# A change to a kernel

A Trainium2 kernel in raw Bass. Each change is traced through the code before it is run; then its result is given, and at the end why.

## The inputs

From the reference program:

~~~python
D_MODEL = 2048
BATCH = 1
SEQ = 512
DEPTH = 1
DEC_BATCH = 8
DEC_SEQ = 4
PAST_LEN = 4096
PAGE_SIZE = 128
HEAD = 128
D_MIX = D_MODEL
D_A = D_MIX // 4
D_B = D_MIX // 4
D_C = D_MIX - D_A - D_B
H_A = D_A // HEAD
DQ_A = HEAD // 2
DV_A = HEAD
H_B = D_B // HEAD
DH_B = HEAD
CMP_BLOCK = 64
N_SEL = 16
WINDOW = 512
H_C = D_C // HEAD
DQK_C = HEAD // 2
DV_C = HEAD
CONV_W = 4
MLSTM_CHUNK = 64
Q_BLOCK = 128
EPS = 1e-6
IN_WIDTHS = (
    H_A * 2 * DQ_A, H_A * 2 * DQ_A, D_A, D_A,
    D_B, 6 * DH_B, 3 * H_B, D_B,
    2 * H_C * DQK_C, D_C, 2 * H_C, D_C, D_C,
)
N_IN = sum(IN_WIDTHS)
kernel_name = 'hybrid_diffattn_nsa_mlstm_step'
_drawn_inputs = setup_inputs
def setup_inputs(seed: int = 0) -> dict:
    key = jax.random.key(seed)
    ks = jax.random.split(key, 32)
    n_pages = PAST_LEN // PAGE_SIZE
    used = DEC_BATCH * n_pages
    n_pool = used + max(1, used // 4)
    win_buf = min(WINDOW, PAST_LEN)
    nrm = jax.random.normal
    inp = {}
    inp['x_prompt'] = nrm(ks[0], (BATCH, SEQ, D_MODEL), jnp.float32)
    inp['x_sample'] = nrm(ks[1], (DEC_BATCH, DEC_SEQ, D_MODEL), jnp.float32)
    inp['cache_a_kv'] = nrm(ks[2], (DEPTH, n_pool, PAGE_SIZE, 2, H_A, HEAD), jnp.float32)
    inp['cache_b_kv'] = nrm(ks[3], (DEPTH, n_pool, PAGE_SIZE, 4, DH_B), jnp.float32)
    inp['state_b_win'] = nrm(ks[4], (DEPTH, DEC_BATCH, win_buf, 2, DH_B), jnp.float32)
    inp['state_c_conv'] = nrm(ks[5], (DEPTH, DEC_BATCH, CONV_W - 1, 2 * H_C * DQK_C), jnp.float32)
    inp['state_c_C'] = 0.1 * nrm(ks[6], (DEPTH, DEC_BATCH, H_C, DV_C, DQK_C), jnp.float32)
    inp['state_c_n'] = 0.1 * nrm(ks[7], (DEPTH, DEC_BATCH, H_C, DQK_C), jnp.float32)
    inp['state_c_m'] = nrm(ks[8], (DEPTH, DEC_BATCH, H_C), jnp.float32)
    perm = jax.random.permutation(ks[9], n_pool)
    inp['page_table'] = perm[:used].reshape(DEC_BATCH, n_pages).astype(jnp.int32)
    inp['norm_g'] = 1.0 + 0.02 * nrm(ks[10], (DEPTH, D_MODEL), jnp.float32)
    inp['w_in'] = nrm(ks[11], (DEPTH, D_MODEL, N_IN), jnp.float32) * D_MODEL ** -0.5
    inp['w_out'] = nrm(ks[12], (DEPTH, D_MIX, D_MODEL), jnp.float32) * D_MIX ** -0.5
    inp['a_qk_g'] = 1.0 + 0.02 * nrm(ks[13], (DEPTH, 2, DQ_A), jnp.float32)
    inp['a_lambda'] = 0.1 * nrm(ks[14], (DEPTH, 4, DQ_A), jnp.float32)
    inp['a_out_g'] = 1.0 + 0.02 * nrm(ks[15], (DEPTH, DV_A), jnp.float32)
    inp['b_qk_g'] = 1.0 + 0.02 * nrm(ks[16], (DEPTH, 4, DH_B), jnp.float32)
    inp['b_cmp_w'] = (1.0 + 0.1 * nrm(ks[17], (DEPTH, 2, CMP_BLOCK), jnp.float32)) / CMP_BLOCK
    inp['c_conv_w'] = nrm(ks[18], (DEPTH, CONV_W, 2 * H_C * DQK_C), jnp.float32) * CONV_W ** -0.5
    inp['c_conv_b'] = 0.02 * nrm(ks[19], (DEPTH, 2 * H_C * DQK_C), jnp.float32)
    gate_noise = 0.1 * nrm(ks[20], (DEPTH, 2, H_C), jnp.float32)
    inp['c_gate_b'] = gate_noise + jnp.array([0.0, 3.0], jnp.float32)[None, :, None]
    inp['c_out_g'] = 1.0 + 0.02 * nrm(ks[21], (DEPTH, DV_C), jnp.float32)
    return inp
def setup_inputs(seed=0):
    import zlib
    import numpy as np
    out = dict(_drawn_inputs(seed))
    spreads = {}
    factors = {'cache_b_kv': 6.674,
     'a_qk_g': 3.63,
     'a_out_g': 8.0,
     'b_qk_g': 4.117,
     'b_cmp_w': 8.0,
     'c_out_g': 8.0}
    for name, (base, spread) in spreads.items():
        noise = np.random.default_rng([zlib.crc32(name.encode()), seed]).standard_normal(out[name].shape)
        drawn = base * np.exp(spread * noise) if base else spread * noise
        out[name] = __import__('jax').numpy.asarray(drawn.astype(out[name].dtype))
    for name, factor in factors.items():
        out[name] = (out[name] * factor).astype(out[name].dtype)
    return out
~~~

## The kernel

This version passes the check below. Parts that the changes do not touch are left out, as marked.

~~~python
from contextlib import ExitStack
import concourse.bass as bass
from concourse import mybir
F32 = mybir.dt.float32
I32 = mybir.dt.int32
F32R = mybir.dt.float32r
ACT = mybir.ActivationFunctionType
ALU = mybir.AluOpType
AX_X = mybir.AxisListType.X
P = 128
D = 2048
KC = D // P
SEQ = 512
DB, DT = 8, 4
# ... lines 15 to 20 left out
HA, HB, HC = 4, 4, 8
# ... lines 22 to 33 left out
RING, EARLY = 4, 2
SLAB = 512
# ... lines 36 to 68 left out
    def sem(self, name):
        self.used.append(self.nc.alloc_semaphore(f"{self.name}_{name}"))
        return self.used[-1]
# ... lines 72 to 75 left out
        self.eng, self.sem, self.n = eng, sem, 0
# ... lines 77 to 80 left out
class Projection:
    PC, RING, NP = 2, 4, KC // 2
    SLOTS = len(SLABS) * NP
    POOLED = [g if g <= 40 else 40 + (g - 40) // 2 if g <= 48 else 44 + (g - 48) * 20 // 16 for g in range(8 * DB + 1)]
    def __init__(self, nc, d, k, s):
        self.nc, self.d, self.k = nc, d, k
        PC, RING = self.PC, self.RING
# ... lines 88 to 116 left out
        self.wv = d.w_in.rearrange("(c p) n -> p c n", p=P)
# ... lines 118 to 176 left out
    def split_high(self, act, g):
# ... lines 178 to 181 left out
        act.activation(self.whi[:, g % self.RING, :, 0:n], self.w[:, g % self.RING, :, 0:n],
                       ACT.Copy).then_inc(self.whi_ready, 1)
    def act_slot(self, act, g):
# ... lines 185 to 188 left out
        if g < 8 * DB and g % 2:
            for q in range(self.POOLED[g - 1], self.POOLED[g + 1]):
                if q % 8 == 7:
                    act.wait_ge(self.pages_used, q + 1)
                    act.activation(self.k.pkv[:, q // 8, :], self.ps[7][:, 0:HEAD], ACT.Copy).then_inc(self.pooled_out, 1)
# ... lines 194 to 436 left out
def project(nc, d, k, a, end):
    with Stage(nc, "px") as s:
# ... lines 439 to 457 left out
        tp = [a.ps[4 + i][:, :].rearrange("p (c r) -> p c r", c=4) for i in range(4)]
# ... lines 459 to 465 left out
        with nc.Block() as block:
# ... lines 467 to 485 left out
            def _(pool):
                pool.memset(k.ident[:], 0.0).then_inc(made, 1)
# ... lines 488 to 507 left out
            def _(act):
                load_x(act, 1)
                load_x(act, 3)
                for n, (t, q) in enumerate(parts):
                    if t < PT:
                        act.wait_ge(xg_ready, n + 1)
                        act.activation(a.xhi[:, 4 * q:4 * q + 4, P * t:P * t + P], xg[:, n % 3, :, :],
                                       ACT.Copy).then_inc(xhi_ready, 1)
# ... lines 516 to 582 left out
class SampleBlocks:
# ... lines 584 to 648 left out
    def pe(self, pe):
# ... lines 650 to 664 left out
        pe.transpose(bank[0:NBLK, 256:256 + P], self.pd[:], k.ident[:]).then_inc(self.pd_turned, 1)
# ... lines 666 to 683 left out
    def act_begin(self, act):
        k = self.k
        for a, v in ((0, self.kc), (1, self.vc)):
            act.activation(v, k.pkv[64 * a:64 * a + 64, :, :], ACT.Copy).then_inc(self.drained, 1)
# ... lines 688 to 714 left out
    def dve(self, dve, row_copied, sample_turns):
# ... lines 716 to 758 left out
        for i in range(4):
            part = slice(32 * i, 32 * i + 16)
# ... lines 761 to 763 left out
class PromptBlocks:
# ... lines 765 to 792 left out
    def pe(self, pe, all_turned):
# ... lines 794 to 806 left out
        pe.transpose(cx[:, 256:288], self.kc[:], k.ident[0:32, 0:32]).then_inc(self.turned, 1)
# ... lines 808 to 816 left out
    def act(self, act):
# ... lines 818 to 821 left out
        act.activation(self.kc[:], cx[0:32, 0:HEAD], ACT.Copy).then_inc(self.drained, 1)
        act.activation(k.vcp[:], cx[32:64, 0:HEAD], ACT.Copy).then_inc(self.drained, 1)
# ... lines 824 to 873 left out
def load_group(nc, d, k, sp, m, a, b, wait=None):
# ... lines 875 to 885 left out
def decode_masks(pool, k, zeroed, made):
# ... lines 887 to 911 left out
    for c in range(2):
        pool.affine_select(out=v, in_=v, compare_op=ALU.not_equal, fill=1.0, base=-4 * c,
                           pattern=[[-32, HA], [-1, 4]], channel_multiplier=1).then_inc(made, 1)
# ... lines 915 to 933 left out
def prompt_attend(nc, d, k, out):
# ... lines 935 to 942 left out
    with Stage(nc, "pa") as s:
# ... lines 944 to 952 left out
        tp = s.ps("tp", [P, 4, P])
# ... lines 954 to 982 left out
        NA = [sum(1 for v in pvs[:i] if v[2] == 0) for i in range(NPV + 1)]
# ... lines 984 to 989 left out
        with nc.Block() as block:
            @block.sync
            def _(sp):
                for t in TURNS:
                    r0, rows = TILES[t]
                    for x, (c0, c1) in enumerate(((0, T_AV), (T_BQ, TW))):
                        sp.dma_start(tile(t)[0:rows, row_col(c0):row_col(c0) + c1 - c0],
                                     d.proj[r0:r0 + rows, c0:c1]).then_inc(rows_loaded[2 * t + x], 16)
# ... lines 998 to 1025 left out
            def _(pool):
# ... lines 1027 to 1033 left out
                pool.tensor_copy(one[:], k.ident[:]).then_inc(made, 1)
# ... lines 1035 to 1122 left out
            def _(act):
# ... lines 1124 to 1132 left out
                def copy_rows(t):
                    r0, rows = TILES[t]
                    for q in range(NQ):
                        n, m = NQ * TURNS.index(t) + q, min(4, XCH - 4 * q)
                        act.wait_ge(row_turned, n + 1)
                        act.activation(k.turned(q, m, t),
                                       row_banks[n % 2][:, :].rearrange("p (c r) -> p c r", c=4)[:, 0:m, 0:rows],
                                       ACT.Copy).then_inc(row_copied, 1)
# ... lines 1141 to 1221 left out
class LateTiles:
# ... lines 1223 to 1230 left out
        self.scores, self.tp, self.po = banks
# ... lines 1232 to 1251 left out
    def steps(self):
        end = PT + self.NU
        for at in range(2 * end + 5):
            x, odd = divmod(at, 2)
# ... lines 1256 to 1268 left out
    def pe(self, pe):
# ... lines 1270 to 1278 left out
        def turn(j):
            kind, i = self.jobs[j]
            if kind == "blocks":
                if j:
                    pe.wait_ge(self.copied, j)
                for h in range(HB):
                    last = pe.transpose(self.tp[0:8, h, :], k.pc[:, HB * i + h, :], k.ident[:])
# ... lines 1286 to 1295 left out
            for b in range(t + 1):
                last = pe.transpose(self.tp[:, b, :], src[:, P * b:P * b + P], k.ident[:])
# ... lines 1298 to 1325 left out
    def act(self, act):
# ... lines 1327 to 1338 left out
        def copy(j):
# ... lines 1340 to 1343 left out
            if kind == "blocks":
                act.activation(self.pcT[:], self.tp[0:8, :, :], ACT.Copy).then_inc(self.copied, 1)
                return
            t = self.pvs[i][1]
            act.activation(self.wT[:, 0:t + 1, :], self.tp[:, 0:t + 1, :], ACT.Copy).then_inc(self.copied, 1)
# ... lines 1349 to 1404 left out
def decode_attend(nc, d, k, out):
    NG = PAGES // 4
    ORDER = [("page", 0), ("page", 1), ("win", 0), ("page", 2), ("page", 3), ("new", 0), ("page", 4),
             ("page", 5), ("page", 6), ("page", 7)]
    G = len(ORDER)
    steps = [(b, what, p) for b in range(DB) for what, p in ORDER]
    N = len(steps)
    NA, NB_ = NG + 1, NG + 3
    NC = NA + NB_
    S0, W0 = NA, NA + NG + 1
# ... lines 1415 to 1420 left out
    a_of = {n: a for a, n in enumerate(a_steps)}
# ... lines 1422 to 1428 left out
    tp_at = {job: i for i, job in enumerate(tp_order)}
    with Stage(nc, "da") as s:
# ... lines 1431 to 1439 left out
        pT = s.sb("pT", [P, 2, 4, HA, 8])
        pTb = s.sb("pTb", [P, 2, 2, 4, 16])
        nm = s.sb("nm", [P, 2, NC])
        l = s.sb("l", [P, 2, NC])
        wt = s.sb("wt", [P, 2, NC])
        st = s.sb("st", [P, 4])
        mm, ll, oa, os_ = out.mm, out.ll, out.oa, out.os
        ob = s.sb("ob", [P, 2, NC, HEAD])
# ... lines 1448 to 1451 left out
        tp = [s.ps(f"tp{i}", [P, 4, P]) for i in range(2)]
# ... lines 1453 to 1456 left out
        gs, gt, go = s.ps("gs", [P, 512]), s.ps("gt", [P, 4, P]), s.ps("go", [P, 4, HEAD])
        guest = LateTiles(nc, d, k, s, (gs, gt, go))
# ... lines 1459 to 1476 left out
        pb_copied = s.sem("pb_copied")
        summed = s.sem("summed")
        o_copied = s.sem("o_copied")
        centred = s.sem("centred")
# ... lines 1481 to 1486 stand in the diff
        with nc.Block() as block:
            @block.sync
            def _(sp):
                for n, (b, what, p) in enumerate(steps):
# ... lines 1491 to 1497 left out
                    elif what == "win":
# ... lines 1499 to 1516 left out
            def _(pe):
                def bank_free(job):
# ... lines 1519 to 1525 left out
                    elif jobs[n][x] % 2 == 0:
# ... lines 1527 to 1529 left out
                def turn(n, x):
                    b, what, p = steps[n]
                    j = jobs[n][x]
                    if what == "page" and j in (0, HA):
# ... lines 1534 to 1539 left out
                    for c in range(4):
                        src = (pw[:, c, 0:HEAD] if what == "win" else
                               pa[(b * NG + p) % RING][:, c, HEAD * j:HEAD * j + HEAD] if j < HA else
                               pb[(b * NG + p) % RING][:, c, 0:HEAD])
                        last = pe.transpose(bank[:, c, :], src, k.ident[:])
                    last.then_inc(turned, 1)
                def score(n):
# ... lines 1547 to 1549 left out
                    if what != "win":
# ... lines 1551 to 1553 left out
                        for h in range(HA):
# ... lines 1555 to 1562 left out
                    for i in range(4):
                        if what == "new":
                            for x in range(2):
                                last = pe.matmul(sbp[32 * i:32 * i + 32, NS * x:NS * x + NS], k.qb[:, b, :],
                                                 k.keys_s[:, HA + x, :], start=True, stop=True)
                        else:
                            last = pe.matmul(sbp[32 * i:32 * i + 32, 0:P], k.qb[:, b, :],
                                             kT[:, HA, P * i:P * i + P], start=True, stop=True)
                    last.then_inc(scored_b, 1)
                def turn_p(n):
                    b, what, p = steps[n]
                    if what != "win":
# ... lines 1575 to 1578 left out
                        if what == "page":
                            for c in range(4):
                                pe.transpose(pt[:, c, :], e[:, a % 2, P * c:P * c + P], k.ident[:])
                        else:
                            pe.transpose(pt[0:NS, 0, :], e[:, a % 2, 0:NS], k.ident[:])
# ... lines 1584 to 1587 left out
                    if what == "new":
                        pe.transpose(ptb[0:NS, 0:P], eb[:, n % 2, 0:NS], k.ident[:])
                        last = pe.transpose(ptb[0:NS, P:2 * P], eb[:, n % 2, NS:2 * NS], k.ident[:])
                    else:
                        last = pe.transpose(ptb[:, 0:P], eb[:, n % 2, :], k.ident[:])
                    last.then_inc(p_turned, 1)
                def values(n):
# ... lines 1595 to 1599 left out
                    if what == "page":
                        r = (b * NG + p) % RING
                        for c in range(4):
                            for h in range(HA):
# ... lines 1604 to 1608 left out
                    elif what == "win":
# ... lines 1610 to 1612 left out
                    else:
                        for h in range(HA):
# ... lines 1615 to 1625 left out
                for n in range(N + 2):
# ... lines 1627 to 1640 left out
                        next(tiles, None)
                    for x in range(3, own):
                        turn(n, x)
                    if n >= 2:
# ... lines 1645 to 1650 stand in the diff
                    if n >= N or x >= len(jobs[n]) or jobs[n][x] % 2:
                        return
                    at, j = first_turn[n] + x, jobs[n][x]
                    act.wait_ge(turned, at + 1)
                    if n:
                        act.wait_ge(scored_b, n)
                    act.activation(kT[:, j, :].rearrange("p (c n) -> p c n", c=4), tp[tp_at["key", n, x] % 2][:],
                                   ACT.Copy).then_inc(act_copied, 1)
                def softmax(n):
# ... lines 1660 to 1671 left out
                    if what == "new":
                        for x, c in ((0, W0 - 1), (1, W0 + 1)):
                            last = act.activation(eb[:, n % 2, NS * x:NS * x + NS], sb_[:, n % 2, NS * x:NS * x + NS], ACT.Exp,
                                                  bias=nm[:, b % 2, c:c + 1], accum_out=l[:, b % 2, c:c + 1])
                    else:
                        c = S0 + p if what == "page" else W0
# ... lines 1678 to 1680 left out
                def copy_p(n):
# ... lines 1682 to 1685 left out
                    if steps[n][1] == "new":
                        ins = act.activation(pTb[0:NS, n % 2, :, :, :], wide[0:NS, 0:2, :, 0:16], ACT.Copy)
                    else:
                        ins = act.activation(pTb[:, n % 2, 0, :, :], wide[:, 0, :, 0:16], ACT.Copy)
                    ins.then_inc(pb_copied, 1)
                def copy_o(n):
# ... lines 1692 to 1696 left out
                    if what == "page":
                        last = act.activation(ob[:, b % 2, p:S0 + p + 1:S0, :], pair, ACT.Copy)
                    elif what == "win":
                        last = act.activation(ob[:, b % 2, W0, :], po[:, HEAD:2 * HEAD], ACT.Copy)
                    else:
                        act.activation(ob[:, b % 2, NG:S0 + NG + 1:S0, :], pair, ACT.Copy)
                        last = act.activation(ob[:, b % 2, W0 + 1, :], po[:, 2 * HEAD:3 * HEAD], ACT.Copy)
                    last.then_inc(o_copied, 1)
                def weigh_last():
# ... lines 1706 to 1708 left out
                    for c in range(S0, NC):
                        last = act.activation(ob[:, i, c, :], ob[:, i, c, :], ACT.Copy, scale=wt[:, i, c:c + 1])
                    last.then_inc(last_weighed, 1)
# ... lines 1712 to 1736 left out
                        if b == DB - 1:
                            weigh_last()
                    if n >= guest.FROM:
                        next(tiles, None)
# ... lines 1741 to 1746 stand in the diff
            def _(dve):
                step = Chain(dve, dve_step)
                def copy_turn(n, x):
                    if n >= N or x >= len(jobs[n]) or jobs[n][x] % 2 == 0:
# ... lines 1751 to 1757 left out
                def row_max(n):
# ... lines 1759 to 1777 left out
                    elif what == "win":
# ... lines 1779 to 1785 left out
                    if what == "new":
                        ins = dve.tensor_reduce(nm[:, b % 2, W0 - 1:W0 + 2:2], sb_[:, n % 2, 0:2 * NS].rearrange(
                            "p (x n) -> p x n", x=2), AX_X, ALU.max, negate=True)
                    else:
                        c = S0 + p if what == "page" else W0
# ... lines 1791 to 1805 left out
                def finish(b, part):
                    i = b % 2
                    groups = ((0, NA), (S0, W0), (W0, NC))
                    if part == 0:
# ... lines 1810 to 1812 left out
                        for (c0, c1), at in zip(groups, least):
                            last = dve.tensor_reduce(at, nm[:, i, c0:c1], AX_X, ALU.min)
                        step(last)
                        for (c0, c1), at in zip(groups, least):
                            last = dve.tensor_scalar(wt[:, i, c0:c1], nm[:, i, c0:c1], -1.0, at, ALU.mult, ALU.add)
                        last.then_inc(centred, 1)
                    elif part == 1:
# ... lines 1820 to 1822 left out
                        for (c0, c1), at in zip(groups, (st[:, 1:2], ll[:, b:b + 1], ll[:, DB + b:DB + b + 1])):
                            last = dve.tensor_reduce(at, l[:, i, c0:c1], AX_X, ALU.add)
                        step(last)
                        step(dve.reciprocal(st[:, 2:3], st[:, 1:2]))
                        step(dve.tensor_scalar(wt[:, i, 0:NA], wt[:, i, 0:NA], st[:, 2:3], coef[:, 0:1], ALU.mult, ALU.mult))
                    elif part in (2, 3):
                        c0, c1 = ((0, NA), (S0, NC))[part - 2]
# ... lines 1830 to 1840 stand in the diff
                                          ALU.add).then_inc(combined, 1)
                dve.wait_ge(spread, 1)
                dve.tensor_copy(late_a[:].rearrange("p b n -> p (b n)"), sa[:, 0:DB * NS])
                dve.tensor_copy(late_b[0:32, :, :].rearrange("p b n -> p (b n)"), sa[0:32, 0:DB * NS])
                dve.memset(late_b[32:64, :, :], NEG)
# ... lines 1846 to 1855 left out
                for n in range(N + 10):
# ... lines 1857 to 1862 left out
                    part = (n - 3) % G
                    if n >= G + 3 and part < 7 and (n - 3) // G <= DB:
                        finish((n - 3) // G - 1, part)
# ... lines 1866 to 1869 left out
def hosted(nc, host, first, last, guest):
    def beats(part, g):
        for _ in range(4 if g % host.NP < host.NP - 1 else 0):
            next(part, None)
    with nc.Block() as block:
        @block.sync
        def _(sp):
            part = guest.sp(sp)
            for g in range(first, last):
                host.sp_slot(sp, g)
                beats(part, g)
            for _ in part:
# ... lines 1882 to 1889 left out
        def _(act):
            part = guest.act(act)
            for g in range(first, last):
                host.act_slot(act, g)
                beats(part, g)
            for _ in part:
                pass
        @block.vector
        def _(dve):
            part = guest.dve(dve)
            for g in range(first, last):
                host.dve_slot(dve, g)
                beats(part, g)
            for _ in part:
                pass
        @block.tensor
        def _(pe):
            part = guest.pe(pe)
            for g in range(first, last):
                host.pe_slot(pe, g, part)
            for _ in part:
                pass
class Convolve:
# ... lines 1913 to 1948 left out
    def sp(self, sp):
# ... lines 1950 to 1960 left out
        for t, (r0, rows) in enumerate(TILES):
# ... lines 1962 to 1986 left out
    def pe(self, pe):
        k = self.k
        for n, (what, t, h) in enumerate(self.JOBS):
# ... lines 1990 to 1994 left out
            elif what == "old":
# ... lines 1996 to 2001 left out
            for c in range(4):
                col = P * (4 * h + c)
                p0 = 32 if what == "w" else 0
                last = pe.transpose(self.tp(n)[:, c, 0:rows], src[0:rows, col:col + P],
                                    k.ident[p0:p0 + rows, p0:p0 + rows])
# ... lines 2007 to 2009 left out
        for a in range(2):
            pe.wait_ge(self.copied, self.N - 1 + a)
            for t in range(PT):
                last = pe.transpose(self.banks[a][0:HC, P * t:P * t + P], self.gin[:, t, HC * a:HC * a + HC], k.ident[:])
            last.then_inc(self.g_turned, 1)
            yield
        for a in range(2):
            last = pe.transpose(self.banks[2][0:HC, NS * a:NS * a + NS], self.gin[0:NS, 4, HC * a:HC * a + HC],
                                k.ident[0:NS, 0:NS])
# ... lines 2019 to 2022 left out
        for t, (r0, rows) in enumerate(TILES):
# ... lines 2024 to 2028 left out
            for c in range(4):
                last = pe.transpose(self.tp(t)[0:rows, c, :], k.qkT[:, 4 + c, r0:r0 + rows], k.ident[:])
# ... lines 2031 to 2048 left out
    def dve(self, dve):
# ... lines 2050 to 2052 left out
        for n, (what, t, h) in enumerate(self.JOBS):
# ... lines 2054 to 2059 left out
            elif what == "old":
                ins = dve.tensor_copy(self.xs[:, c, :, 0:3], tp[:, :, 0:3 * DB].rearrange("p c (b t) -> p c b t", b=DB))
            elif t < PT:
# ... lines 2063 to 2098 left out
        for x in range(4):
            dve.wait_ge(self.sig_done, x + 1)
            part = k.qkT[:, 2 * x:2 * x + 2, :]
# ... lines 2102 to 2423 left out
class SampleMemory:
# ... lines 2425 to 2454 left out
        self.c0 = s.sb("c0", [P, DB, HC, DC])
# ... lines 2456 to 2495 left out
    def sp(self, sp):
# ... lines 2497 to 2500 left out
        for i in range(DB):
            sp.dma_start(self.c0[:, i, :, :], d.c_C[i].rearrange("h v n -> v h n")).then_inc(self.st_loaded, 16)
# ... lines 2503 to 2518 left out
        for i in range(DB):
            sp.dma_start(d.C_s[i].rearrange("h v n -> v h n"), self.c0[:, i, :, :]).then_inc(self.out_stored, 16)
# ... lines 2521 to 2553 left out
    def pe(self, pe):
# ... lines 2555 to 2575 left out
        pe.transpose(self.bz[0:NS, 160:160 + HC], self.row[:, 3, :], k.ident[0:HC, 0:HC]).then_inc(self.n_turned, 1)
# ... lines 2577 to 2586 left out
        for y in range(2):
# ... lines 2588 to 2593 left out
            pe.matmul(self.bx[:, 0:P], k.ident[:], self.mask[:], start=False, stop=True).then_inc(self.scored, 1)
# ... lines 2595 to 2622 left out
        pe.transpose(self.bz[0:DB, HC:2 * HC], self.mt[:].rearrange("p (b t) -> p b t", b=DB)[:, :, DT - 1],
                     k.ident[0:HC, 0:HC]).then_inc(self.end_turned, 1)
# ... lines 2625 to 2644 left out
    def dve(self, dve):
# ... lines 2646 to 2681 left out
        for i in range(DB):
# ... lines 2683 to 2686 left out
            if i == 1:
                dve.wait_ge(self.cs_exped, 1)
                dve.tensor_tensor(self.diag[:], k.ident[0:HC, 0:HC].unsqueeze(2).broadcast_to([HC, HC, DB]),
# ... lines 2690 to 2729 left out
        for h in range(HC):
            step(dve.tensor_tensor(self.c0[:, :, h, :], self.c0[:, :, h, :], self.csb[:, h, :].unsqueeze(2).broadcast_to(
                [P, DB, DC]), ALU.mult))
            dve.wait_ge(self.updated, h + 1)
            dve.tensor_tensor(self.c0[:, :, h, :], self.c0[:, :, h, :], (self.bx, self.by)[h % 2][:].rearrange(
# ... lines 2735 to 2743 left out
class Output:
    NSL = D // SLAB
    PC = 2
    NP = KC // PC
    SLOTS = NSL * NP
    RING, AHEAD = 4, 2
    TURN = [0, 1, 2, 3, PT]
    LAST = len(TURN) - 1
    LATE = 2 * NP
    Q = SLAB // 4
    def __init__(self, nc, d, k, f):
        self.nc, self.d, self.k, self.f = nc, d, k, f
        k.front = f.sb("front", [P, 2, 5 * 1024])
        k.kT = f.sb("kT", [P, HA + 1, 512])
        k.pw = f.sb("pw", [P, 4, 256])
        k.both = f.sb("both", [P, 4 * HA])
# ... lines 2760 to 2786 left out
        self.wv = d.w_out.rearrange("(c p) n -> p c n", p=P)
# ... lines 2788 to 2801 left out
    def load_w(self, sp, g):
        j, c = divmod(g, self.NP)
        sp.dma_start(self.w[g % self.RING], self.wv[:, self.PC * c:self.PC * c + self.PC, SLAB * j:SLAB * j + SLAB]).then_inc(
            self.w_loaded[g % self.RING], 16)
    def pool_gates(self, pool):
# ... lines 2807 to 2811 left out
        for i, g in enumerate((d.a_out_g, d.c_out_g)):
# ... lines 2813 to 2839 left out
    def square_c(self, act, u, h0, h1, scratch):
# ... lines 2841 to 2843 left out
        for h in range(h0, h1):
            act.activation(self.square_place(act, scratch, rows), self.hc[i][0:rows, HEAD * h:HEAD * h + HEAD], ACT.Square,
                           accum_out=self.ss[0:rows, t, HA + h:HA + h + 1]).then_inc(self.squared, 1)
# ... lines 2847 to 2853 left out
    def root(self, act, u):
        t = self.TURN[u]
        rows = TILES[t][1]
        act.wait_ge(self.squared, (HA + HC) * (u + 1))
        act.activation(self.rooted_of[0:rows, t, :], self.ss[0:rows, t, :], ACT.Sqrt, bias=self.k.eps[0:rows, :],
                       scale=1.0 / HEAD).then_inc(self.rooted, 1)
    def run(self):
        nc, d, k, f = self.nc, self.d, self.k, self.f
        NSL, PC, NP, SLOTS, RING, AHEAD, TURN, LAST, LATE, Q = (
            self.NSL, self.PC, self.NP, self.SLOTS, self.RING, self.AHEAD, self.TURN, self.LAST, self.LATE, self.Q)
# ... lines 2864 to 2867 left out
        with Stage(nc, "ou") as s:
# ... lines 2869 to 2872 left out
            self.w.append(s.sb("w", [P, PC, SLAB])[:])
            w = self.w
            whi = s.sb("whi", [P, NP, PC, SLAB], F32R)
            wlo = s.sb("wlo", [P, NP, PC, SLAB], F32R)
            out = s.sb("out", [P, PT, SLAB])
            wx = [kept[:, x:x + 1024].rearrange("p (c n) -> p c n", c=PC) for x in (0, 2048)]
            ms = kept[:, 1024:1536].rearrange("p (c n) -> p c n", c=KC)
            out4 = kept[:, 1536:2048].rearrange("p (j n) -> p j n", j=NSL)
            oo = kept[0:4 * HA, :].rearrange("p (x b n) -> p x b n", x=3, b=DB)
            joint = k.front[0:2 * DB, 0, 0:512].rearrange("p (x n) -> p x n", x=4)
            small = k.front[0:2 * DB, 0, 512:608].rearrange("p (x n) -> p x n", x=3)
            share = k.front[:, 0, 608:624]
            ps = [s.ps(f"ps{i}", [P, SLAB]) for i in range(5)]
            tp = [s.ps(f"tp{i}", [P, SLAB]) for i in range(3)]
            halves = (tp[1], tp[2], tp[1], tp[2], ps[PT], tp[0])
            wx_loaded = s.sems("wx_loaded", 2)
            x_loaded = s.sems("x_loaded", 5)
            dve_step = s.sem("dve_step")
            mixed = s.sem("mixed")
# ... lines 2892 to 2899 left out
            wx_used = s.sem("wx_used")
# ... lines 2901 to 2906 left out
            j_shared = s.sem("j_shared")
            j_back = s.sem("j_back")
# ... lines 2909 to 2912 left out
            att_stored = s.sem("att_stored")
            with nc.Block() as block:
                @block.sync
                def _(sp):
                    def load_w(g):
                        if RING <= g < LATE + RING:
                            sp.wait_ge(wlo_ready, g - RING + 1)
# ... lines 2920 to 2931 stand in the diff
                    def load_x(j, t):
                        r0, rows = TILES[t]
                        if j:
                            sp.wait_ge(stored[t], 16 * j)
                        sp.dma_start(out[:, t, :], d.x_prompt[r0:r0 + rows, SLAB * j:SLAB * j + SLAB]).then_inc(x_loaded[t], 16)
                    def store(j, t):
                        r0, rows = TILES[t]
                        sp.wait_ge(y_ready[t], j + 1)
                        sp.dma_start(d.y_p[r0:r0 + rows, SLAB * j:SLAB * j + SLAB], out[:, t, :]).then_inc(stored[t], 16)
                    def store_samples(j, many):
                        sp.wait_ge(y_ready[PT], many)
                        for i in range(4):
                            sp.dma_start(d.y_s[:, SLAB * j + Q * i:SLAB * j + Q * i + Q],
                                         out4[NS * i:NS * i + NS, j, :]).then_inc(stored[PT], 16)
                    def store_attended():
# ... lines 2947 to 2949 left out
                        for x in range(3):
                            for h in range(HA):
                                c = 512 * x + HEAD * h
                                sp.dma_start(place[:, :, c:c + HEAD], oo[4 * h:4 * h + 4, x, :, :]).then_inc(att_stored, 16)
# ... lines 2954 to 2965 left out
                    for j in range(1, NSL):
                        for c in range(NP):
# ... lines 2968 to 2970 left out
                            if c == 1:
                                for t in (3,) if j == 1 else range(PT):
                                    store(j - 1, t)
                                for t in (3,) if j == 1 else range(PT):
                                    load_x(j, t)
# ... lines 2976 to 2993 stand in the diff
                    store_samples(1, 4)
                    for t in range(5):
# ... lines 2996 to 3003 stand in the diff
                        j, c = divmod(g, NP)
                        act.wait_ge(w_loaded[g % RING], 16 * (g // RING + 1))
                        if j:
                            act.wait_ge(w_used, g - NP + 1)
                        act.activation(whi[:, c, :, :], w[g % RING], ACT.Copy).then_inc(whi_ready, 1)
                    def high(u, q):
# ... lines 3010 to 3012 left out
                        if t < PT:
                            scale = (gain[:, 0:1], 1.0, gain[:, 1:2], gain[:, 1:2])[q]
                            act.activation(mhi[:, 4 * q:4 * q + 4, P * t:P * t + P],
                                           tp[m % 3][:].rearrange("p (c n) -> p c n", c=4), ACT.Copy,
                                           scale=scale).then_inc(high_ready, 1)
                        else:
                            v = tp[m % 3][:].rearrange("p (c n) -> p c n", n=NS)
                            for c0, c1, scale in ((0, 4, gain[:, 0:1]), (4, 8, 1.0), (8, KC, gain[:, 1:2])):
                                act.activation(ms[:, c0:c1, :], v[:, c0:c1, :], ACT.Copy,
                                               scale=scale).then_inc(ms_ready, 1)
                    def copy_out(x):
                        act.wait_ge(gathered, x + 1)
                        act.activation(oo[:, x // 2, 4 * (x % 2):4 * (x % 2) + 4, :],
                                       halves[x][0:4 * HA, :].rearrange("p (a n) -> p a n", a=4), ACT.Copy).then_inc(out_act, 1)
# ... lines 3027 to 3032 left out
                    self.square_a(act, 1, 0, HA, ps[PT])
                    self.root(act, 1)
                    for u in range(1, PT):
                        if u + 1 < PT:
                            self.square_c(act, u + 1, 0, HC, ps[PT])
                            self.square_a(act, u + 1, 0, HA, ps[PT])
                            self.root(act, u + 1)
                        for q in range(4):
# ... lines 3041 to 3054 stand in the diff
                        if g == LATE + 1:
                            high(LAST, 0)
                @block.vector
                def _(dve):
                    step = Chain(dve, dve_step)
                    def mix_a(u):
# ... lines 3061 to 3066 left out
                        for h in range(HA):
# ... lines 3068 to 3070 left out
                        last.then_inc(mixed, 1)
                    def mix_b(u):
# ... lines 3073 to 3077 left out
                        dve.tensor_tensor(b[0], b[0], zab[i][0:rows, 512:1024], ALU.mult).then_inc(mixed, 1)
                    def mix_c(u, half):
# ... lines 3080 to 3083 left out
                        for h in range(4 * half, 4 * half + 4):
                            v = slice(HEAD * h, HEAD * h + HEAD)
                            last = dve.scalar_tensor_tensor(c[:, v], c[:, v], rn[0:rows, t, HA + h:HA + h + 1],
                                                            zc[i][0:rows, v], ALU.mult, ALU.mult)
                        last.then_inc(mixed, 1)
# ... lines 3089 to 3120 left out
                    def join_maxima():
# ... lines 3122 to 3124 left out
                        dve.tensor_tensor(quarter(joint[:, 0, :]), small[:, 0, :].unsqueeze(1).broadcast_to([2 * DB, 4, 32]),
                                          quarter(tp[0][0:2 * DB, 0:P]), ALU.subtract).then_inc(j_centred, 1)
                    def join_sums():
                        dve.wait_ge(j_exped, 1)
                        step(dve.tensor_tensor(joint[:, 2, :], joint[:, 1, :], tp[0][0:2 * DB, P:2 * P], ALU.mult))
                        step(dve.tensor_reduce(small[:, 1, :], joint[:, 2, :].rearrange("p (i r) -> p r i", i=4), AX_X, ALU.add))
                        step(dve.reciprocal(small[:, 2, :], small[:, 1, :]))
                        dve.tensor_tensor(quarter(joint[:, 3, :]), quarter(joint[:, 1, :]),
                                          small[:, 2, :].unsqueeze(1).broadcast_to([2 * DB, 4, 32]), ALU.mult).then_inc(j_shared, 1)
                    def scale_parts():
                        dve.wait_ge(j_back, 1)
                        step(dve.tensor_copy(share, tp[0][:, 2 * P:2 * P + 2 * DB]))
                        for x in range(2):
                            dve.tensor_tensor(self.os[:, x, :, :], self.os[:, x, :, :],
                                              share[:, DB * x:DB * x + DB].unsqueeze(2).broadcast_to([P, DB, HEAD]),
                                              ALU.mult).then_inc(j_ready, 1)
# ... lines 3141 to 3157 left out
                            add_x(0, u - 2)
                    add_x(0, 2)
                    for g in range(NP, NP + AHEAD):
                        low_w(g)
                    add_x(0, 3)
# ... lines 3163 to 3174 stand in the diff
                            mix(LAST)
                        if g % NP == NP - 1:
                            j = g // NP
                            for t in range(PT):
                                add_x(j, t)
                            if g > LATE:
                                dve.wait_ge(raw_used, NP * (j - 1))
                                add_samples(j, ps[PT])
                                dve.wait_ge(wx_used, NP * (j - 1))
                                add_samples(j - 2, tp[0])
                @block.tensor
                def _(pe):
                    def turn(u):
                        t = TURN[u]
                        rows, i = TILES[t][1], u % 2
                        for q in range(4):
                            m = first_quad[t] + (q if t < PT else 0)
                            pe.wait_ge(mixed, 4 * u + q + 1)
# ... lines 3193 to 3196 left out
                            for c in range(4):
                                at = P * c if t < PT else NS * (4 * q + c)
                                last = pe.transpose(tp[m % 3][:, at:at + rows], src[:, P * c:P * c + P],
                                                    k.ident[0:rows, 0:rows])
                            if t < PT or q == 3:
                                last.then_inc(turned, 1)
                    def multiply(j, c, t):
                        for i in range(PC):
                            kc = PC * c + i
# ... lines 3206 to 3212 left out
                        elif c == NP - 1:
                            last.then_inc(product_ready[t], 1)
                    def multiply_samples(acc, raw, c):
                        for i in range(PC):
                            kc = PC * c + i
# ... lines 3218 to 3221 left out
                    def gather(x):
                        if x < 2:
                            pe.matmul(halves[x][0:4 * HA, :], k.both[:], self.oa[:, 4 * x:4 * x + 4, :], start=True,
# ... lines 3225 to 3238 left out
                    for j in range(1, NSL):
                        for c in range(NP):
                            g = NP * j + c
                            pe.wait_ge(wlo_ready, g + 1)
# ... lines 3243 to 3248 stand in the diff
                                pe.transpose(tp[0][0:2 * DB, 0:P], self.mm[:], k.ident[:])
                                pe.transpose(tp[0][0:2 * DB, P:2 * P], self.ll[:], k.ident[:]).then_inc(j_turned, 1)
# ... lines 3251 to 3260 stand in the diff
                                    gather(x)
                            if g < LATE:
                                continue
                            if g == LATE:
                                turn(LAST)
                                pe.wait_ge(ms_ready, 3)
                            if g == LATE + NP:
                                pe.wait_ge(y_ready[PT], 1)
                            multiply_samples(ps[PT], w[g % RING], c).then_inc(raw_used, 1)
                            x = g - LATE
                            pe.wait_ge(wx_loaded[x % 2], 16 * (x // 2 + 1))
                            if x == NP:
                                pe.wait_ge(y_ready[PT], 2)
                            multiply_samples(tp[0], wx[x % 2], c).then_inc(wx_used, 1)
# ... lines 3275 to 3279 left out
def attend(nc, d, k, keep):
    with Stage(nc, "mx") as m:
# ... lines 3282 to 3303 left out
        with Stage(nc, "at") as a:
            k.one = a.sb("one", [P, P], F32R)
            k.after = a.sb("after", [P, P], F32R)
# ... lines 3307 to 3310 left out
            k.keysT = a.sb("keysT", [P, HA + 2, SEQ])
            k.q_late = a.sb("q_late", [P, HA + HB, P * (PT - EARLY_T)])
            k.qa = a.sb("qa", [P, DB, HA, 32])
            k.qb = a.sb("qb", [P, DB, 32])
            k.keys_s = a.sb("keys_s", [P, HA + 2, NS])
# ... lines 3316 to 3324 left out
            with Stage(nc, "ap") as p:
                k.q_early = p.sb("q_early", [P, HA + HB, P * EARLY_T])
# ... lines 3327 to 3334 left out
class Kept(Names):
    def keys(self, x):
        return self.keysT[:, x - X_AK if x < X_BQ else x - X_KS + HA, :]
    def queries(self, x, t):
        i = x if x < X_AK else x - X_BQ + HA
# ... lines 3340 to 3352 left out
OUTPUTS = [(1, SEQ, D), (DB, DT, D), (1, 1, SEQ, 2, HA, HEAD), (1, DB, DT, 2, HA, HEAD),
# ... lines 3354 to 3356 left out
def build(nc, a, o):
# ... lines 3358 to 3384 left out
    with Stage(nc, "all") as s:
        k.ident = s.sb("ident", [P, P])
        stages(nc, d, k, s)
def kernel(**inputs):
# ... lines 3389 to 3397 left out
    o = [nc.dram_tensor(f"out_{i}", shape, F32, kind="ExternalOutput").ap() for i, shape in enumerate(OUTPUTS)]
# ... lines 3399 to 3401 left out
~~~

## The check

Each version is built for the chip and then run in the instruction-level simulator with its race detector on. The run must end, and the outputs must be finite and agree with the reference within bounds. A version can fail by a data race, a semaphore race, a deadlock, NaN or inf, wrong values, a read of memory that it has not written, or a refusal by the build. The simulator fills memory that was never written with NaN and refuses most reads of bytes that still belong to an earlier tile.

## Change 1, to the kernel above

~~~diff
--- before.py
+++ after.py
@@ -1481,6 +1481,7 @@
         weighed = s.sem("weighed")
         combined = s.sem("combined")
         last_weighed = s.sem("last_weighed")
+        last_summed = s.sem("last_summed")
         at = {(b, what, p): n for n, (b, what, p) in enumerate(steps)}
         def a_col(what, p):
             return p if what == "page" else NG
@@ -1645,6 +1646,11 @@
                         values(n - 2)
                 for _ in tiles:
                     pass
+                pe.wait_ge(last_weighed, 1)
+                for x, (c0, c1) in enumerate(((S0, W0), (W0, NC))):
+                    for c in range(c0, c1):
+                        last = pe.matmul(go[:, x, :], k.ident[:], ob[:, (DB - 1) % 2, c, :], start=c == c0, stop=c == c1 - 1)
+                last.then_inc(last_summed, 1)
             @block.scalar
             def _(act):
                 def copy_turn(n, x):
@@ -1741,6 +1747,8 @@
                 for _ in tiles:
                     pass
                 out.square_a(act, 0, 1, HA, sa)
+                act.wait_ge(last_summed, 1)
+                act.activation(os_[:, :, DB - 1, :], go[:, 0:2, :], ACT.Copy)
                 out.root(act, 0)
                 out.square_c(act, 1, 0, HC, sa)
             @block.vector
@@ -1830,11 +1838,10 @@
                         if part == 2:
                             dve.wait_ge(o_copied, (b + 1) * G)
                         if part == 3 and b == DB - 1:
-                            dve.wait_ge(last_weighed, 1)
                             return
                         step(dve.tensor_tensor(ob[:, i, c0:c1, :], ob[:, i, c0:c1, :], wt[:, i, c0:c1].unsqueeze(2).broadcast_to(
                             [P, c1 - c0, HEAD]), ALU.mult))
-                    else:
+                    elif part == 4 or b < DB - 1:
                         c0, c1 = groups[part - 4]
                         out = (oa[:, b, :], os_[:, 0, b, :], os_[:, 1, b, :])[part - 4]
                         dve.tensor_reduce(out, ob[:, i, c0:c1, :].rearrange("p g n -> p n g"), AX_X,
@@ -2920,12 +2927,6 @@
                         elif g >= RING:
                             sp.wait_ge(raw_used, g - LATE - RING + 1)
                         self.load_w(sp, g)
-                    def load_again(x):
-                        j, c = divmod(x, NP)
-                        if x >= 2:
-                            sp.wait_ge(wx_used, x - 1)
-                        sp.dma_start(wx[x % 2], self.wv[:, PC * c:PC * c + PC, SLAB * j:SLAB * j + SLAB]).then_inc(
-                            wx_loaded[x % 2], 16)
                     def load_tile(u):
                         sp.wait_ge(turned, first_quad[TURN[u - 1]])
                         self.load_tile(sp, u)
@@ -2976,18 +2977,13 @@
                                 if j == NSL - 1:
                                     store_samples(2, 1)
                                     store_samples(0, 2)
-                            if g == NP + 5:
+                            if g == NP + 3:
                                 store_attended()
-                            if g == NP + 6:
                                 sp.wait_ge(att_stored, 16 * 3 * HA)
                                 load_tile(LAST)
                                 for i in range(4):
                                     sp.dma_start(out4[NS * i:NS * i + NS, :, :],
                                                  d.x_sample.rearrange("r (j i n) -> i r j n", i=4, n=Q)[i]).then_inc(x_loaded[PT], 16)
-                                load_again(0)
-                                load_again(1)
-                            if g > LATE and g - LATE + 1 < LATE:
-                                load_again(g - LATE + 1)
                     store_samples(3, 3)
                     for t in range(PT):
                         store(NSL - 1, t)
@@ -2996,8 +2992,17 @@
                         sp.wait_ge(stored[t], (16 if t < PT else 64) * NSL)
                 @block.gpsimd
                 def _(pool):
+                    pool.wait_ge(mixed, 1)
                     for u in range(1, len(TURN)):
                         self.weigh(pool, u)
+                    for x in range(LATE):
+                        j, c = divmod(x, NP)
+                        if x < 2:
+                            pool.wait_ge(att_stored, 16 * 3 * HA)
+                        else:
+                            pool.wait_ge(wx_used, x - 1)
+                        pool.dma_start(wx[x % 2], self.wv[:, PC * c:PC * c + PC, SLAB * j:SLAB * j + SLAB]).then_inc(
+                            wx_loaded[x % 2], 16)
                 @block.scalar
                 def _(act):
                     def high_w(g):
@@ -3041,14 +3046,14 @@
                             high(u, q)
                     for g in range(NP, SLOTS):
                         high_w(g)
-                        if g == NP + 3:
+                        if g == NP + 2:
                             act.wait_ge(j_centred, 1)
                             act.activation(joint[:, 1, :], joint[:, 0, :], ACT.Exp).then_inc(j_exped, 1)
                             copy_out(0)
                             copy_out(1)
-                        if g == NP + 6:
+                        if g == NP + 4:
                             copy_out(2)
-                        if g == NP + 7:
+                        if g == LATE:
                             self.square_c(act, LAST, 0, HC, ps[PT])
                             self.square_a(act, LAST, 0, HA, ps[PT])
                             self.root(act, LAST)
@@ -3163,12 +3168,12 @@
                     for g in range(NP, SLOTS):
                         if g + AHEAD < SLOTS:
                             low_w(g + AHEAD)
-                        if g == NP + 1:
+                        if g == NP:
                             join_maxima()
                             join_sums()
+                        if g == NP + 1:
+                            scale_parts()
                         if g == NP + 2:
-                            scale_parts()
-                        if g == NP + 4:
                             for x in range(3, 6):
                                 copy_out(x)
                         if g == NP + 6:
@@ -3243,6 +3248,10 @@
                             for t in range(PT):
                                 if c == 0:
                                     pe.wait_ge(y_ready[t], j)
+                                if g == NP + 1 and t == 2:
+                                    pe.wait_ge(j_shared, 1)
+                                    pe.transpose(tp[0][:, 2 * P:2 * P + 2 * DB], joint[:, 3, :],
+                                                 k.ident[0:2 * DB, 0:2 * DB]).then_inc(j_back, 1)
                                 multiply(j, c, t)
                             if g == NP:
                                 pe.wait_ge(low_ready, 4 * PT)
@@ -3251,10 +3260,6 @@
                                 gather(0)
                                 gather(1)
                             if g == NP + 2:
-                                pe.wait_ge(j_shared, 1)
-                                pe.transpose(tp[0][:, 2 * P:2 * P + 2 * DB], joint[:, 3, :],
-                                             k.ident[0:2 * DB, 0:2 * DB]).then_inc(j_back, 1)
-                            if g == NP + 4:
                                 pe.wait_ge(j_ready, 2)
                                 pe.wait_ge(out_act, 2)
                                 for x in range(2, 6):
~~~

### Trace

1. The diff, in order.
- decode_attend: new semaphore `last_summed`.
- PE tail: waits `last_weighed`, then sums `ob[:, (DB-1)%2, c, :]` into `go[:, x, :]` by identity matmuls.
- ACT tail: waits `last_summed`, copies `go[:, 0:2, :]` to `os_[:, :, DB-1, :]`.
- DVE `finish`: the `last_weighed` wait goes; parts 5 and 6 are skipped for the last b.
- Output SP: `load_again` is removed; `store_attended` and the LAST loads move to NP+3.
- Output Pool: a wait on `mixed`, then the 16 `wx` loads.
- Output ACT: exp and copies 0,1 move to NP+2, copy 2 to NP+4, the LAST squares to LATE.
- Output DVE: joins at NP, `scale_parts` at NP+1, copies 3 to 5 at NP+2.
- Output PE: the `j_back` transpose moves inside NP+1 before t=2; gathers 2 to 5 move to NP+2.

2. The arithmetic of the new sum. NG = PAGES//4, and ORDER holds 8 pages, so NG=8, NA=9, NB_=11, NC=20, S0=9, W0=18. x=0 sums columns 9..17 and x=1 sums 18..19, the same as `groups[1]` and `groups[2]`. `matmul(go, ident, ob)` gives ident.T @ ob = ob, [128,128] F32 each. Output `go[:, 0:2, :]` is 256 fp32 columns of one bank. The x=1 `start` clears the bank's bits, which the Trainium skill's PSUM page says concerns bits and not data; the x=0 group is already finished, so its sums stay. ACT reads [P,2,128] and writes `os_[:,0:2,7,:]`, [P,2,128]. Shapes agree.

3. Is every `ob` byte ready for PE? Columns S0..NC of i=1 are scaled by ACT in `weigh_last`, whose last instruction increments `last_weighed` to 1. DVE part 3 returns for b=7, and part 2 touches columns 0..8 only. ACT's queue is strict FIFO, so the last increment covers the earlier scalings. PE reads after it. Closed.

4. Does any wait count the two missing `combined` increments? b=0..6 give 3 each, 21, and b=7 gives 1: 22 in all. The reuse of an `ob` slot concerns b up to 7 reusing b=5, needing at most 18 if the wait is on the completed sums two steps back. That waiting line is left out; no printed wait asks for more than 22. Part 4 for b=7 still sums columns 0..8 after the chained part 2.

5. Is `go` free when PE starts? `go` is the guest's `po`. PE drains its own guest generator first, so its own writes are finished in program order. The guest's last reader of `po` is on ACT or DVE. `last_weighed` follows `weigh_last`, which needs DVE's `centred` for b=7. That is part 0 at n-3=80, so n=83, and ACT weighs after that. If the guest's last evacuation is issued before that point on its engine, `last_weighed` orders it. `FROM`, `NU` and the evacuation lines are left out, so this is not settled in print; it stays an open risk. On the other side, ACT's read of `go` follows `last_summed`, on PE's last matmul, and matmuls complete in order.

6. Can the tail deadlock? PE's wait needs ACT's weighing, inside ACT's main loop; ACT's wait on `last_summed` comes after its loop, its guest and `square_a`. PE has handed over all its guest work before it waits. No cycle. The next stage starts after the block ends and sees `os_`.

7. Output, around g=8 (NP=8, AHEAD=2, LATE=16). DVE at g=8 runs `low_w(10)`, then the joins. `low_w(10)` needs ACT `high_w(10)`, which precedes ACT's `j_centred` wait at g=10. PE at g=8 has `wlo_ready` 9 and `y_ready` 1, multiplies, transposes the maxima and gives `j_turned`, then gathers 0 and 1. DVE centres, ACT exponentiates, DVE finishes `j_shared`. ACT's copies 0,1 need `gathered` 2, from g=8. The chain runs.

8. g=9 on PE: `wlo_ready` 10 is met by the time `low_w(9)` ran, before the loop. Before t=2, PE waits `j_shared`, which DVE gives at g=8, then transposes joint [16,128] into `tp[0][:,256:272]`, [128,16]. Do the interleaved matmuls suffer? They accumulate in `ps[t]`, other banks. DVE's reads of `tp[0]` precede `j_shared`, so no bank conflict. DVE at g=9 needs `low_w(11)`, hence ACT `high_w(11)`, which ACT reaches after copies 0,1. Then `scale_parts` raises `j_ready` to 2.

9. g=10: PE waits `j_ready` 2 and `out_act` 2, then gathers 2..5 into `tp[1]`, `tp[2]`, `ps[4]`, `tp[0]`. Copies 0,1 have emptied the first two, and `share` was read out of `tp[0]` before `j_ready`. DVE `low_w(12)` needs ACT `high_w(12)`, issued before copy 2. Closed.

10. SP at g=11 now blocks until the stores land. What is needed? ACT's copy 2 after `high_w(12)`, and DVE's copies after `low_w(12)`. w slot 12 must be loaded before SP blocks. With `AHEAD`=2 it is issued at SP g=10; the call itself is in left-out lines. At the old placement, g=13, copy 2 came at ACT g=14, one slot ahead of `store_attended`; now it is 12 against 11, the same lead. `joint` and `share` lie in `k.front` slot 0; `load_tile(LAST)` follows `att_stored`, hence all their uses.

11. Pool's loads. `wx` covers `kept` 0:1024 and 2048:3072, overlapping `oo`; x=0,1 wait `att_stored` 192 = 16*12, the full count for twelve stores. x=2 waits `wx_used` 1, x=15 waits 14: always the reader of x-2. Each `wx_loaded` has one load in flight. SWDGE takes plain copies. `pool.wait_ge(mixed, 1)` needs DVE's first mix of tile 0, whose gates are not among Pool's u=1..4. Pool reaches the loads after weighing LAST, which SP loads at g=11.

12. The LAST squares at ACT g=16. DVE `mix(LAST)` sits at DVE g=14 after `low_w(16)`, which needs `high_w(16)`; ACT does that before the squares. `high_w(16)` needs `w_used` 9, from PE slot 8, and w slot 16, gated by `wlo_ready` 13. So ACT roots, DVE mixes. PE g=16 waits `y_ready` 2, from DVE g=15, whose `low_w(17)` needs `high_w(17)`, after the squares and before `high(LAST,0)`. PE turns LAST, ACT's `high(LAST,0)` gives `ms_ready` 3. No cycle. `ps[4]` as scratch is written after `att_stored` and before PE's raw product, via `ms_ready`.

13. Weighing. The Output rearrangement closes at each dependency. The riskiest access is PE's write to `go` against the guest's last read; PE's drained guest and the `last_weighed` wait, late at n of 83 or more, are what order it, with the guest's own end unprinted. No printed line shows a fault. The forecast is a pass, with a race on `go` as the main alternative.

Verdict before the run: it passes the check (chance of passing: 70 in 100).

### Result

The version passed the check. It also gave the right result on a Trainium2 chip.

## Why change 1 passed

A near version deadlocked:

~~~text
DeadlockException: Deadlock detected!
simulate(): machine quiescent with 58 timeline(s) still parked — deadlock:
  core 0 I-27692: parked on SemWait { wait: SyncWait { sync_type: semaphore, id: 133, ant_name: Some("ou_wlo_ready"), wait_mode: sem_ge_imm, wait_value: Some(11), wait_reg: None }, receive_overhead_ns: 0 }
  core 0 I-27833: parked on SemWait { wait: SyncWait { sync_type: semaphore, id: 106, ant_name: Some("fr_att_loaded0"), wait_mode: sem_ge_imm, wait_value: Some(48), wait_reg: None }, receive_overhead_ns: 35 }
[cut]
~~~

From that version to this one:

~~~diff
--- before.py
+++ after.py
@@ -3047,5 +3047,5 @@
                     for g in range(NP, SLOTS):
                         high_w(g)
-                        if g == NP + 1:
+                        if g == NP + 2:
                             act.wait_ge(j_centred, 1)
                             act.activation(joint[:, 1, :], joint[:, 0, :], ACT.Exp).then_inc(j_exped, 1)
~~~

The place most likely to break was the ACT wait on `j_centred`, and its slot decides the case. DVE, at its first trip (g=8), calls `low_w(g + AHEAD)` = `low_w(10)` before `join_maxima()`, which raises `j_centred`. `low_w(10)` in turn appears to need ACT's `high_w(10)`; the body of `low_w` is left out. With `if g == NP + 2:`, ACT issues `high_w(10)` at g=10 and only then waits. DVE can therefore finish `low_w(10)`, centre the maxima and release ACT.

The near version had `if g == NP + 1:`. ACT waited after `high_w(9)`, so `high_w(10)` was never issued, DVE stuck in `low_w(10)`, and `j_centred` never rose.

The message fits. `ou_wlo_ready` stays at 10, because `low_w(9)` was the last to finish, and a wait for 11 is parked. The message names no engine: likely it is SP's `load_w(14)`, 14 - 4 + 1 = 11, since PE should already stop on `j_shared` at g=9. The wait on `fr_att_loaded0` for 48 is likely Pool's, for the last tile that SP never loaded.

The rule comes from the code: in-order queues, and the order of calls within one trip. The chip run of this version also gave the right result.

The trace in hindsight. The forecast was right. Step 7 decided it: "`low_w(10)` needs ACT `high_w(10)`, which precedes ACT's `j_centred` wait at g=10".

Step 10 is false in "one slot ahead of `store_attended`": old copy 2 at ACT g=14 is one slot after SP's 13, as the new 12 is after 11. Its "issued at SP g=10" was a guess on left-out lines; the parked wait for 11 suggests SP reached `load_w(14)` before its g=11 store, a lead of at least 3.

Steps 4 and 5 rested partly on left-out lines. The pass settles the `go` doubt of step 5 for the simulated run, and the chip run also came out right.

To carry over. When a cross-engine wait is moved to an earlier trip of a loop with lookahead, check whether the signalling engine first needs a later trip's output from the waiting engine: here `j_centred` lies behind `low_w(g + AHEAD)`.
